# A change to a kernel

A Trainium2 kernel in raw Bass. Each change is traced through the code before it is run; then its result is given, and at the end why.

## The inputs

From the reference program:

~~~python
D_MODEL = 1024
BATCH = 1
SEQ = 256
DEPTH = 1
DN_HEADS = 4
DN_HEAD_DIM = 128
DN_WIDTH = DN_HEADS * DN_HEAD_DIM
DN_CONV = 4
DN_CHUNK = 64
MB_HEADS = 8
MB_HEAD_DIM = 64
MB_WIDTH = MB_HEADS * MB_HEAD_DIM
MB_BLOCK = 256
MB_TOPK = 3
MB_QCHUNK = 32
N_BRANCH = 2
IN_COLS = 4 * DN_WIDTH + 2 * DN_HEADS + 4 * MB_WIDTH + N_BRANCH * D_MODEL
NORM_EPS = 1e-6
LRU_W = 256
LRU_BLOCKS = 4
LRU_BLOCK_W = LRU_W // LRU_BLOCKS
LRU_C = 8.0
CONV_W = 4
MLSTM_HEADS = 4
MLSTM_HEAD_DIM = 64
MLSTM_W = MLSTM_HEADS * MLSTM_HEAD_DIM
MLSTM_CHUNK = 64
SB_HEADS = 4
SB_HEAD_DIM = 64
SB_W = SB_HEADS * SB_HEAD_DIM
SB_BLOCK = 128
FF = ((8 * D_MODEL // 3 + 255) // 256) * 256
EPS = 1e-6
SPLIT_SIZES = (LRU_W, LRU_W, 2 * MLSTM_W, MLSTM_W, MLSTM_W, MLSTM_HEADS, MLSTM_HEADS,
               SB_W, SB_W, SB_W, D_MODEL, D_MODEL, D_MODEL)
IN_COLS_2 = sum(SPLIT_SIZES)
GRID_W = 64
N_MEM = 256
HEAD_DIM = 64
NA_HEADS = 6
NA_WIDTH = NA_HEADS * HEAD_DIM
NA_WIN_ROWS = 8
NA_WIN_COLS = 16
def setup_inputs(seed=0):
    out = dict(first_inputs(seed))
    for name, value in second_inputs(seed + 1).items():
        if name != "x":
            out[name + "_2"] = value
    for name, value in third_inputs(seed + 2).items():
        if name != "x":
            out[name + "_3"] = value
    return out
def setup_inputs(seed=0):
    import zlib
    import numpy as np
    out = dict(_drawn_inputs(seed))
    spreads = {}
    factors = {'g_pre': 3.109,
     'g_post': 3.6,
     'dn_norm_g': 3.835,
     'norm_mix_g_2': 2.998,
     'lru_ba_2': 8.0,
     'lru_bx_2': 8.0,
     'mlstm_ig_b_2': 31.297,
     'norm_mix_g_3': 3.825,
     'norm_mem_g_3': 26.001,
     'na_rpb_3': 35.48,
     'rw_mu_w_3': 33.098,
     'rw_w2_3': 8.598,
     'rw_a0_3': 3.324,
     'rw_k_k_3': 43.4,
     'rw_k_a_3': 4.801,
     'rw_ln_g_3': 45.096,
     'rw_ln_b_3': 43.984,
     'norm_ffn_g_3': 23.167,
     'norm_final_g_3': 8.112,
     'norm_ffn_g_2': 5.696}
    for name, (base, spread) in spreads.items():
        noise = np.random.default_rng([zlib.crc32(name.encode()), seed]).standard_normal(out[name].shape)
        drawn = base * np.exp(spread * noise) if base else spread * noise
        out[name] = jnp.asarray(drawn.astype(out[name].dtype))
    for name, factor in factors.items():
        out[name] = (out[name] * factor).astype(out[name].dtype)
    return out
~~~

## The kernel

This version passes the check below. Parts that the changes do not touch are left out, as marked.

~~~python
from collections import Counter
from contextlib import ExitStack
import concourse.bass as bass
from concourse import mybir
import numpy as np
F32 = mybir.dt.float32
ALU = mybir.AluOpType
ACT = mybir.ActivationFunctionType
AX_X = mybir.AxisListType.X
P = 128
S = 256
TT = S // P
D = 1024
DC = D // P
BANK = 512
TILE = 512
RING = 6
SLOT = DC * TILE
# ... lines 19 to 34 left out
EXP, CAP, EFF = 16, 2 * S // 16, 2 * D
# ... lines 36 to 81 left out
    at, places = 0, {}
# ... lines 83 to 86 left out
PARAM_ROWS = {
# ... lines 88 to 104 left out
class Chip:
    def __init__(self, nc, ctx, ins):
        self.nc, self.ins = nc, ins
# ... lines 108 to 111 left out
        self.ring = sb("ring", RING * SLOT)
# ... lines 113 to 127 left out
        self.ps = ctx.enter_context(nc.psum_tensor("ps", [P, 8, BANK], F32))
# ... lines 129 to 134 left out
        self.w_landed = [sem(f"w_landed{u}") for u in range(RING)]
        self.tile_done = [sem(f"tile_done{u}") for u in range(RING)]
        self.psum_free = [sem(f"psum_free{u}") for u in range(2)]
        self.tiles = [0] * RING
# ... lines 139 to 145 left out
        self.count = {"products": 0, "vectors": 0, "activations": 0, "pools": 0, "loads": 0}
# ... lines 147 to 165 left out
        at = TT * 3840 - (of - n) * DC * S
# ... lines 167 to 170 left out
    def slot(self, slot, width):
        return self.ring[:, slot * SLOT:(slot + 1) * SLOT].rearrange("p (c n) -> p c n", n=width)
    def const(self, name):
        at, n = self.places[name]
        return self.constants[:, at:at + n]
    def col(self, name, n=0):
        group, row, _, _, _ = PARAM_ROWS[name]
# ... lines 178 to 185 left out
        self.k, self.at, self.end = k, first_slot * SLOT, RING * SLOT
# ... lines 187 to 195 left out
def issue(k, sp, loads):
    for slot, before, dst, src in loads:
        sp.wait_ge(k.tile_done[slot], before + 1)
        sp.dma_start(dst, src).then_inc(k.w_landed[slot], 16)
# ... lines 200 to 206 left out
class Stream:
# ... lines 208 to 210 left out
            n = part["tiles"]
# ... lines 212 to 226 left out
    def ahead(self):
# ... lines 228 to 233 left out
def project(k, hT, stream, narrow=None, vector=None, between=None, sync=None, gpsimd=None, ahead=()):
# ... lines 235 to 247 left out
    def _(sp):
# ... lines 249 to 251 left out
        for n, part in enumerate(stream.parts):
            beside(n, "sync", sp)
            def load(i, u, slot):
                dst, src = stream.tile(part, 2 * i + u, slot)
                sp.wait_ge(k.tile_done[slot], i + (part["start"][slot] + 1))
                sp.dma_start(dst, src).then_inc(k.w_landed[slot], 16)
            each_tile(sp, part["tiles"], part["first_slot"], load, skip=part["skip"])
        issue(k, sp, ahead)
    @block.tensor
    def _(pe):
        k.wait_finished(pe, "vector", "scalar", "gpsimd")
        for index, part in enumerate(stream.parts):
            if narrow and index == 1:
                w, out, n, landed = narrow
                pe.wait_ge(k.late_landed, landed)
# ... lines 267 to 274 left out
            def multiply(i, u, slot):
                wt = k.ring[:, slot * SLOT:(slot + 1) * SLOT].rearrange("p (c n) -> p c n", n=TILE)
                pe.wait_ge(k.w_landed[slot], i * 16 + 16 * (part["start"][slot] + 1))
# ... lines 278 to 289 left out
                last.then_inc(k.tile_done[slot], 1)
            each_tile(pe, part["tiles"], part["first_slot"], multiply)
# ... lines 292 to 294 left out
    def _(act):
        k.wait_finished(act, "tensor", "vector", "gpsimd")
        for index, part in enumerate(stream.parts):
# ... lines 298 to 302 left out
            def copy(i, u, slot):
                act.wait_ge(k.tile_done[slot], i + (part["start"][slot] + 2))
# ... lines 305 to 308 left out
            each_tile(act, part["tiles"], part["first_slot"], copy)
# ... lines 310 to 325 left out
    first, n = part["first_slot"], part["tiles"]
    for slot, m in ((first, (n + 1) // 2), (1 - first, n // 2)):
# ... lines 328 to 347 left out
def tok_part(k, w, col, width, tiles, rows, at, func=ACT.Copy):
    return {"w": columns(w, col, width), "width": width, "tiles": tiles, "channel_major": False,
            "out": to_tok(k, rows, at, width), "func": func}
def gate_part(k, w, col, tiles, gate, chunk=0):
# ... lines 352 to 354 left out
class Merge:
# ... lines 356 to 365 left out
        for half in range(2):
# ... lines 367 to 372 left out
        self.before = self.STEPS if earlier else Counter()
# ... lines 374 to 380 left out
    def wait_out(self, k, engine, t, h):
        if (t, h) == (1, 1):
            slot, before = self.out[1]
            engine.wait_ge(k.tile_done[slot], before + 2)
        else:
            engine.wait_ge(self.out_done, self.before["out_done"] + 2 * t + h + 1)
def branch_products(k, pe, m):
    nc = k.nc
    for i, (p, b) in enumerate(m.order):
        br = m.branches[b]
        if p == 0:
            if "landed" in br:
                pe.wait_ge(br["landed"], 16)
            else:
                pe.wait_ge(k.w_landed[br["slot"]], 16 * (br["before"] + 1))
# ... lines 396 to 402 left out
        if m.ends_tile(p, b):
            last.then_inc(k.tile_done[br["slot"]], 1)
        else:
            last.then_inc(m.branch_done, 1)
def merge_branches(k, dve, m):
    nc = k.nc
    done = 0
    for i, (p, b) in enumerate(m.order):
        br = m.branches[b]
        pair = slice(2 * p, 2 * p + 2)
        if m.ends_tile(p, b):
            dve.wait_ge(k.tile_done[br["slot"]], br["before"] + 2)
# ... lines 415 to 419 left out
        if b == 0:
            nc.vector.tensor_tensor(m.mixed[:, pair, :], sums, gate, ALU.mult).then_inc(m.branch_read, 1)
# ... lines 422 to 429 left out
def output_product(k, pe, m, t, h, c):
    if (t, h) == (0, 0) and c % 2 == 0:
        pe.wait_ge(m.merged, m.before["merged"] + c // 2 + 1)
    slot, before = m.out[c // 4]
    if (t, h) == (0, 0) and c % 4 == 0:
        pe.wait_ge(k.w_landed[slot], 16 * (before + 1))
    product = k.nc.tensor.matmul(k.ps[:, 4 + 2 * t + h, :], m.mixed[:, c, t * P:(t + 1) * P], k.slot(slot, D)[:, c % 4, h * BANK:(h + 1) * BANK],
                                 start=c == 0, stop=c == DC - 1)
    if (t, h) == (1, 1) and c % 4 == 3:
        product.then_inc(k.tile_done[slot], 1)
# ... lines 440 to 444 left out
        last = k.nc.tensor.transpose(k.ps[:, 4 + 2 * t + c // 4, c % 4 * P:(c % 4 + 1) * P], m.rows[:, t, c * P:(c + 1) * P], k.const("ident"))
# ... lines 446 to 450 left out
        last = k.nc.scalar.activation(k.hT[:, c, t * P:(t + 1) * P], k.ps[:, 4 + 2 * t, c * P:(c + 1) * P], ACT.Copy, scale=gain(c))
# ... lines 452 to 455 left out
        last = k.nc.vector.tensor_scalar(k.hT[:, c, t * P:(t + 1) * P], k.ps[:, 5 + 2 * t, (c - DC // 2) * P:(c - DC // 2 + 1) * P], gain(c), None, ALU.mult)
# ... lines 457 to 459 left out
        self.sums, self.half, self.root, self.rstd = [k.stat[:, 8 * n:8 * n + 8] for n in range(4)]
# ... lines 461 to 464 left out
def first_merge(k, m, tiles, ahead):
# ... lines 466 to 482 left out
        issue(k, sp, [tile["load"] for tile in tiles])
# ... lines 484 to 486 left out
    def _(pe):
# ... lines 488 to 507 left out
        for tile in tiles:
            pe.wait_ge(k.w_landed[tile["slot"]], 16 * (tile["before"] + 1))
# ... lines 510 to 518 left out
        project_rows(mixed_tile, 2, 1, range(DC)).then_inc(k.tile_done[mixed_tile["slot"]], 1)
        project_rows(narrow_tile, 3, 1, range(DC)).then_inc(k.tile_done[narrow_tile["slot"]], 1)
# ... lines 521 to 543 left out
    def _(act):
# ... lines 545 to 568 left out
        for t in range(TT):
            if t == 0:
                act.wait_ge(first_done, 1)
            else:
                act.wait_ge(k.tile_done[mixed_tile["slot"]], mixed_tile["before"] + 2)
# ... lines 574 to 576 left out
            else:
                act.wait_ge(k.tile_done[narrow_tile["slot"]], narrow_tile["before"] + 2)
# ... lines 579 to 610 left out
class GateFill:
    UNITS = 2
    def __init__(self, k, name, tiles, first_slot=None):
        self.tiles, self.loads = [], []
# ... lines 615 to 623 left out
    def products(self, k, pe):
        for i, (slot, before, gate) in enumerate(self.tiles):
            pe.wait_ge(k.w_landed[slot], 16 * (before + 1))
            w = k.slot(slot, TILE)
            for n in range(TILE // P):
# ... lines 629 to 631 left out
                for c in range(DC):
# ... lines 633 to 636 left out
                    elif c == DC - 1 and n == 3:
                        product.then_inc(k.tile_done[slot], 1)
                    yield
    def copy(self, k, act, unit):
        slot, before, gate = self.tiles[unit // 2]
        if unit % 2 == 0:
            act.wait_ge(self.done, unit // 2 + 1)
        else:
            act.wait_ge(k.tile_done[slot], before + 2)
        pair = slice(unit % 2 * 2, unit % 2 * 2 + 2)
        k.nc.scalar.activation(gate[:, pair, :], k.ps[:, unit % 4, :].rearrange("p (c s) -> p c s", s=S), ACT.Sigmoid).then_inc(self.read, 1)
# ... lines 648 to 656 left out
        before = 4 * (n - 1)
# ... lines 658 to 667 left out
    before = 4 * 5
# ... lines 669 to 684 left out
    def sums(bank, at=0):
        return k.ps[:, bank, at:at + 256].rearrange("p (m n) -> p m n", m=4)
    for n in range(1, 6):
        before = 4 * (n - 1)
# ... lines 689 to 695 left out
    before = 4 * 5
# ... lines 697 to 719 left out
    for half in range(2):
# ... lines 721 to 726 left out
    ins = k.ins
    early, late = [(k.constants[:, 0:EARLY_CONSTANTS], ins["constants"][:, 0:EARLY_CONSTANTS])], []
    for name, (g, row, n, at, m) in PARAM_ROWS.items():
# ... lines 730 to 740 left out
def head(k, x, ahead):
# ... lines 742 to 769 left out
    def _(sp):
        k.wait_finished(sp, "tensor", "vector", "scalar", "gpsimd")
        for u in MOD_ORDER:
            sp.dma_start(k.slot(u, TILE), columns(k.ins["w_ada"], 0, TILE)(u)).then_inc(k.w_landed[u], 16)
        issue(k, sp, ahead)
    @block.tensor
    def _(pe):
        k.wait_finished(pe, "vector", "scalar", "gpsimd")
        for u in range(RING):
            pe.sem_inc(k.tile_done[u], 1)
# ... lines 780 to 796 left out
        for at, u in enumerate(MOD_ORDER):
            pe.wait_ge(k.w_landed[u], 16)
            modulation_products(k, cw, k.slot(u, TILE), u).then_inc(k.tile_done[u], 1)
# ... lines 800 to 808 left out
    def _(act):
        k.wait_finished(act, "tensor", "vector", "gpsimd")
        for u in range(2):
            act.sem_inc(k.psum_free[u], 1)
# ... lines 813 to 817 left out
        group, row, n, _, _ = PARAM_ROWS["c"]
        nc.scalar.activation(cw, along(k.cols[:, group, row:row + n], CAP), ACT.Silu).then_inc(k.activations, 1)
# ... lines 820 to 825 left out
        for u in MOD_ORDER[0::2]:
            act.wait_ge(k.tile_done[u], 2)
            nc.scalar.copy(rows[:, u * TILE:(u + 1) * TILE], k.ps[:, u, :]).then_inc(k.activations, 1)
# ... lines 829 to 834 left out
    def _(dve):
# ... lines 836 to 841 left out
        for half in range(2):
            u = MOD_ORDER[2 * half + 1]
            dve.wait_ge(k.tile_done[u], 2)
            nc.vector.tensor_copy(rows[:, u * TILE:(u + 1) * TILE], k.ps[:, u, :]).then_inc(k.vectors, 1)
            dve.wait_ge(k.products, ROWS_TURNED[half])
            group, row, n, _, _ = PARAM_ROWS["b_ada"]
            k.vchain(nc.vector.tensor_tensor(both(k.mod[:, 0:2 * DC], half), both(k.ps[:, half_bank[half], 0:2 * DC], half),
                                             both(k.cols[:, group, row:row + 2 * DC], half), ALU.add))
            group, row, n, _, _ = PARAM_ROWS["g_pre"]
# ... lines 851 to 875 left out
def delta_inputs(k, s, parts):
# ... lines 877 to 885 left out
    MAGNITUDE, DECAYS, ROWS, REST, DIAG, SHIFTED, NORMALISED, COPIED = [v0 + n for n in range(1, 9)]
    SOFTPLUS, SQUARES, NORMS, SCALES = [a0 + n for n in range(1, 5)]
# ... lines 888 to 894 left out
    post_gate_landed, post_gate_done = [k.sem(f"post_gate_{what}") for what in ("landed", "done")]
# ... lines 896 to 900 left out
    def vector(dve):
# ... lines 902 to 917 left out
        dve.sem_inc(k.vectors, 1)
# ... lines 919 to 1004 left out
    def pairs(pe):
# ... lines 1006 to 1042 left out
    half = MB_H // 2
# ... lines 1044 to 1318 left out
    tiles = second_layer_first_tiles(k)
# ... lines 1320 to 1338 left out
        self.sp = k.xs[:, :, :].rearrange("p t n -> p (t n)")[:, 0:4 * (S + P)].rearrange("p (h n) -> p h n", h=4)
        self.f, self.mag, self.i, self.b, self.rows = [k.stat[:, 8 * n:8 * n + 8] for n in range(5)]
        self.rate, self.lru_mag = k.stat[:, 64:66], k.stat[:, 66:68]
def lru_and_weights(k, s, parts, out):
    nc = k.nc
    r, i, a, th, h = s.lru
    g, row, n, _, _ = PARAM_ROWS["lru_lambda_2"]
# ... lines 1346 to 1349 left out
    SOFTPLUS, GATES, DECAYS, ROOT, GELU = [a0 + n for n in (1, 2, 3, 4, 5)]
# ... lines 1351 to 1399 left out
    def vector(dve):
# ... lines 1401 to 1408 left out
        dve.sem_inc(k.vectors, 1)
# ... lines 1410 to 1418 left out
        dve.sem_inc(k.vectors, 1)
        dve.wait_ge(k.activations, GATES)
# ... lines 1421 to 1435 left out
        row = k.ps[:, 4:6, :].rearrange("p b (m n) -> p (b m) n", m=2)
# ... lines 1437 to 1446 left out
def memory_and_sticks(k, s, fill, out, yT, m):
# ... lines 1448 to 1460 left out
    def pair(g):
# ... lines 1462 to 1466 left out
    passed, exps, sticks_done, y_copied, y_turned = [k.sem(f"sticks_{what}") for what in ("passed", "exps", "done", "y_copied", "y_turned")]
    block = k.next_stage()
    @block.sync
    def _(sp):
        k.wait_finished(sp, "tensor", "vector", "scalar", "gpsimd")
        issue(k, sp, m.loads[2:3])
        sp.dma_start(*m.loads[1][2:]).then_inc(m.branches[1]["landed"], 16)
# ... lines 1474 to 1476 left out
    def _(pe):
# ... lines 1478 to 1557 left out
        pe.wait_ge(y_copied, 2)
# ... lines 1559 to 1561 left out
    def _(dve):
# ... lines 1563 to 1588 left out
        def read_sticks(g):
            dve.wait_ge(z_done, g + 1)
            k.vchain(nc.vector.tensor_scalar(z[:, pair(g)], k.ps[:, 4 + 2 * g:6 + 2 * g, 0:W], SB_D ** -0.5, None, ALU.mult))
            softplus_vector(k, dve, z[:, pair(g)], mag[:, pair(g)]).then_inc(z_read, 1)
        def keep(g):
# ... lines 1594 to 1596 left out
            nc.vector.tensor_tensor(sp_[:, pair(g), S:W], sp_[:, pair(g), S:W], over(k.const("upper_strict"), 2), ALU.mult).then_inc(inside, 1)
        def pass_on(g):
# ... lines 1599 to 1601 left out
            nc.vector.tensor_tensor(z[:, pair(g), S:W], z[:, pair(g), S:W], over(k.const("neg_not_upper_strict"), 2), ALU.add).then_inc(passed, 1)
        def copy_values(g):
            dve.wait_ge(sticks_done, g + 1)
            nc.vector.tensor_copy(y_s[:, :, g * P:(g + 1) * P], k.ps[:, 4 + 2 * g, 0:S].rearrange("p (t n) -> p t n", t=TT)).then_inc(y_copied, 1)
# ... lines 1606 to 1619 left out
    def _(act):
# ... lines 1621 to 1628 left out
        def softplus(g):
            act.wait_ge(z_read, g + 1)
            softplus_scalar(k, mag[:, pair(g)]).then_inc(kept, 1)
        def exponential(g):
            act.wait_ge(passed, g + 1)
            nc.scalar.activation(z[:, pair(g)], z[:, pair(g)], ACT.Exp).then_inc(exps, 1)
# ... lines 1635 to 1661 left out
def second_merge_and_ffn(k, m, dst, stream, early, ahead):
# ... lines 1663 to 1667 left out
    n_tiles, first, start, free = part["tiles"], part["first_slot"], part["start"], part["copied"]
# ... lines 1669 to 1689 left out
    def opening_done(engine, count):
        engine.wait_ge(k.vectors, v0 + count)
# ... lines 1692 to 1700 left out
    def landed(engine, n):
        engine.wait_ge(k.w_landed[slot_of(n)], 16 * (start[slot_of(n)] + n // 2 + 1))
# ... lines 1703 to 1720 left out
    def _(sp):
# ... lines 1722 to 1724 left out
        for n in range(part["skip"], n_tiles):
            slot = slot_of(n)
            dst_n, src = stream.tile(part, n, slot)
            sp.wait_ge(k.tile_done[slot], start[slot] + n // 2 + 1)
            sp.dma_start(dst_n, src).then_inc(k.w_landed[slot], 16)
# ... lines 1730 to 1732 left out
    def _(pe):
# ... lines 1734 to 1771 left out
        for n in range(n_tiles):
# ... lines 1773 to 1794 left out
            multiply(chain_sums(n), sums[:, 2], weights[:, 2], False, freed=k.tile_done[slot_of(n)]).then_inc(k.products, 1)
# ... lines 1796 to 1895 left out
class FfnOut:
    def __init__(self, k):
        self.tiles, self.loads = [], []
        for slot, first, n in ((2, 0, 4), (3, 4, 4), (4, 8, 4), (5, 12, 4), (0, 16, 4), (1, 20, 2)):
# ... lines 1900 to 1908 left out
        self.before = Counter()
        self.rows = k.xn
    def wait_out(self, k, engine, t, h):
        if (t, h) == (1, 1):
            slot, before, _, _ = self.tiles[3]
            engine.wait_ge(k.tile_done[slot], before + 2)
# ... lines 1915 to 1918 left out
def ffn_out(k, f, act_t, first, ahead):
    nc = k.nc
    st = MergeStats(k)
    at = FFC * S + 2 * BANK
# ... lines 1923 to 1936 left out
    def _(pe):
        k.wait_finished(pe, "vector", "scalar", "gpsimd")
        def product(t, h, c, order):
            slot, before, at_c, n = f.tile_of(c)
            if (t, h) == (0, 0) and c == at_c:
                pe.wait_ge(k.w_landed[slot], 16 * (before + 1))
# ... lines 1943 to 1951 left out
        for c in order[0:16]:
# ... lines 1953 to 1955 left out
            if c == at_c + n - 1 and slot in (0, 1, 2, 3):
                last.then_inc(k.tile_done[slot], 1)
# ... lines 1958 to 1960 left out
        for c in order[16:22]:
# ... lines 1962 to 1964 left out
            if c in (11, 15):
                last.then_inc(k.tile_done[f.tile_of(c)[0]], 1)
# ... lines 1967 to 1971 left out
        pe.wait_ge(k.w_landed[first["slot"]], 16 * (first["before"] + 1))
# ... lines 1973 to 1978 left out
        project_rows(1, 1, range(DC)).then_inc(k.tile_done[first["slot"]], 1)
# ... lines 1980 to 2004 left out
    def _(act):
# ... lines 2006 to 2022 left out
        for t in range(TT):
            if t == 0:
                act.wait_ge(first_done, 1)
            else:
                act.wait_ge(k.tile_done[first["slot"]], first["before"] + 2)
# ... lines 2028 to 2050 left out
def second_layer(k, stream):
# ... lines 2052 to 2055 left out
    project(k, k.hT, stream, ahead=fill.loads[0:2], **beside)
    k.advance(**counts)
    names = ("w_out_lru_2", "w_out_mlstm_2", "w_out_sb_2")
    m = Merge(k, "second", [{"rows": lambda c, n=n: k.chan[:, (0, 4, 6)[n] + c, PAD:PAD + S], "w": k.ins[name][0], "chunks": 2,
                             "gate": k.gates(3, n), **({"at": 2 * D, "landed": k.sem("second_b_landed")} if n == 1 else {})} for n, name in enumerate(names)],
# ... lines 2061 to 2067 left out
    first = third_layer_first_tile(k)
# ... lines 2069 to 2071 left out
def load_bias(k, sp, tiles, landed):
# ... lines 2073 to 2075 left out
    for r in range(n_rows):
        at = GRID * (1 - r % 2)
        for i in range(n_rows):
            first = (NA_ROWS - 1 - r + i) * cols + NA_COLS - 1 - (GRID - 1)
            src = bass.AP(tensor=rpb.tensor, offset=rpb.offset + first, ap=[[1, GRID], [rows * cols, NA_H], [1, GRID]])
            sp.dma_start(tiles[r // 2][at:at + GRID, :, i * GRID:(i + 1) * GRID], src).then_inc(landed, 16)
# ... lines 2082 to 2084 left out
        first = 2 * SLOT
# ... lines 2086 to 2088 left out
        at = first + 8 * n6
# ... lines 2090 to 2104 left out
        at = first + 5 * n6
# ... lines 2106 to 2116 left out
        rest.at = first + 7 * n6
# ... lines 2118 to 2120 left out
        self.sq, self.extra = [rest.take(TT * RW_W).rearrange("p (t n) -> p t n", t=TT) for _ in range(2)]
def mem_rows(k):
    return k.xn[:, :, :].rearrange("p t n -> p (t n)").rearrange("p (c s) -> p c s", s=S)
def rwkv_inputs(k, s, shifted_parts):
# ... lines 2125 to 2132 left out
    LATENT, DECAY_RATES, RATES, NORMS, DECAYS = [a0 + n for n in range(1, 6)]
# ... lines 2134 to 2136 left out
    mem_landed, mem_summed, mem_normed, mem_turned, mem_ready = [k.sem(f"mem_{what}") for what in ("landed", "summed", "normed", "turned", "ready")]
# ... lines 2138 to 2165 left out
    def vector(dve):
# ... lines 2167 to 2186 left out
        dve.sem_inc(k.vectors, 1)
# ... lines 2188 to 2207 left out
        dve.sem_inc(k.vectors, 1)
# ... lines 2209 to 2213 left out
        dve.sem_inc(k.vectors, 1)
# ... lines 2215 to 2221 left out
    def latent(act):
# ... lines 2223 to 2225 left out
        act.sem_inc(k.activations, 1)
# ... lines 2227 to 2256 left out
    def decays(act):
# ... lines 2258 to 2264 left out
        act.sem_inc(k.activations, 1)
# ... lines 2266 to 2272 left out
def rwkv(k, s, fill, out):
# ... lines 2274 to 2373 left out
        before = v0 + 2 * GROUPS * 4
# ... lines 2375 to 2393 left out
        before = p0 + 2 * GROUPS * 4
# ... lines 2395 to 2419 left out
    def _(pe):
        k.wait_finished(pe, "vector", "scalar", "gpsimd")
        for m, (half, t, dc) in enumerate(units):
# ... lines 2423 to 2426 left out
        for m, (half, t, dc) in enumerate(units):
# ... lines 2428 to 2439 left out
        for step in range(STEPS):
# ... lines 2441 to 2459 left out
            for m, (half, t_m, dc) in enumerate(units):
# ... lines 2461 to 2468 left out
    def _(dve):
# ... lines 2470 to 2475 left out
        for step in range(STEPS):
            t, tk = step // 2, rows64(step % 2)
            dve.wait_ge(k.products, p0 + 4 + 3 * step)
            for half in range(2):
                m = slice(12 * half + 6 * t, 12 * half + 6 * t + 6)
# ... lines 2481 to 2487 left out
        for half in range(2):
            m = slice(12 * half, 12 * half + 12)
# ... lines 2490 to 2509 left out
def group_norm_and_attentions(k, s, fill, out, branch_loads):
    nc = k.nc
    y, bonus, gain, offset, sq, extra = s.y, s.bonus, s.gain, s.offset, s.sq, s.extra
# ... lines 2513 to 2519 left out
    y_turned, y_copied, gains_landed = k.sem("third_y_turned"), k.sem("third_y_copied"), k.sem("rwkv_gains_landed")
# ... lines 2521 to 2551 left out
    def _(pe):
# ... lines 2553 to 2643 left out
        pe.wait_ge(y_copied, 1)
# ... lines 2645 to 2653 left out
        pe.wait_ge(y_copied, 2)
# ... lines 2655 to 2659 left out
    def _(dve):
# ... lines 2661 to 2682 left out
        def normalise():
# ... lines 2684 to 2691 left out
            k.vchain(nc.vector.tensor_tensor(y_rw, y_rw, extra, ALU.add))
            nc.vector.tensor_tensor(y_rw, y_rw, rows[:, :, RW_W:2 * RW_W], ALU.mult).then_inc(rw_done, 1)
        def copy_y(n, chunk, chunks):
# ... lines 2695 to 2698 left out
            last.then_inc(y_copied, 1)
# ... lines 2700 to 2704 left out
        nc.vector.tensor_copy(extra, k.ps[:, 6:8, 0:RW_W]).then_inc(rows_read, 1)
# ... lines 2706 to 2775 left out
class Annex:
    def __init__(self, k, tiles):
        chan = k.chan[:, :, :].rearrange("p c s -> p (c s)")[:, 0:SLOT]
        self.places = {6: k.constants[:, LASTING_CONSTANTS:LASTING_CONSTANTS + SLOT], 7: chan, 8: k.tok[:, 0:SLOT], 9: k.tok[:, SLOT:2 * SLOT]}
        beyond = k.chan[:, :, :].rearrange("p c s -> p (c s)")[:, SLOT:SLOT + D]
        self.split = {10: [k.x[:, 0, :], k.x[:, 1, :], beyond, k.tok[:, 2 * SLOT:2 * SLOT + D]]}
        self.held = [*self.places, *self.split]
        self.landed = k.sem("annex_landed")
        self.all_landed = 16 * (len(self.places) + 4 * len(self.split))
        self.done = k.sem("annex_done")
        self.tiles = tiles
    def load(self, sp, q):
        sp.dma_start(self.places[q], self.tiles[q](0)).then_inc(self.landed, 16)
# ... lines 2789 to 2803 stand in the diff
    router_gain = k.cols[:, group, row:row + DC]
    aff = k.stat[:, 76:76 + 2 * EXP].rearrange("p (t e) -> p t e", t=TT)
    pos = k.stat[:, 32:32 + 2 * EXP].rearrange("p (t e) -> p t e", t=TT)
    top, total = k.stat[:, 64:66], k.stat[:, 66:68]
    best = k.stat[0:EXP, 112:120]
    LOGITS, AFFINITY, PLACES, CHOSEN_PLACES, JUNK = 4, 6, 7, 5, 2
    QUARTER, LAST_BANKS = BANK // 2, (7, 3)
    n_tiles = len(tiles)
    base = list(k.tiles)
# ... lines 2813 to 2822 stand in the diff
    act_t = hT[:, 2 * TILE:3 * TILE].rearrange("p (i j n) -> p i j n", i=4, j=4)
    y = xn[:, 0:D]
    rows = xn[0:EXP, 0:4 * S].rearrange("p (n s) -> p n s", s=S)
    work, chosen, number, ones = [rows[:, n, :] for n in range(4)]
    xe = xn[:, D:D + DC * CAP].rearrange("p (c n) -> p c n", c=DC)
    hot_first, hot_next = [xn[:, at:at + TT * CAP].rearrange("p (t n) -> p t n", t=TT) for at in (1280, 1344)]
    copies = xn[:, 1408:1408 + TT * P].rearrange("p (t n) -> p t n", t=TT)
    way = xn[:, 1664:1664 + S]
    picked = k.xs[:, :, :].rearrange("p t (c n) -> p t c n", c=DC)
# ... lines 2832 to 2838 stand in the diff
    y_copied = [k.sem("y_copied0"), k.sem("y_copied1")]
    first_half = k.sem("first_half_of_result")
    stored = k.sem("stored")
    p0, v0, a0 = k.starts()
    ROUTER, SHIFTED, SHARED, CHOSEN, NUMBERED, HOT = v0 + 1, v0 + 1, v0 + 1 + TT, v0 + 2 + 2 * TT, v0 + 3 + 2 * TT, v0 + 4 + 2 * TT
    EXPONENTIAL, LOGIT, AFFINITIES, POSITIONS = a0, p0, p0 + TT, p0 + TT + 1
    CHOSEN_COPIED = a0 + TT + 1
    GAIN, SQUARED = 16 * (k.count["loads"] + 1), CHOSEN_COPIED + 1
# ... lines 2847 to 2850 left out
    gain = annex.places[7][:, 0:D]
    rows_entered = k.sem("residual_rows_entered")
    st = MergeStats(k)
    out_rows = out.rearrange("b (t p) d -> t p (b d)", p=P)
    def ways_added(engine, t, h):
# ... lines 2856 to 2864 stand in the diff
            return
        u, turn_of_ring = ring_place(q, opening)
        engine.wait_ge(k.tile_done[u], e * first + (base[u] + 2 + turn_of_ring))
    block = k.next_stage()
    @block.sync
    def _(sp):
        k.wait_finished(sp, "tensor", "vector", "scalar", "gpsimd")
        issue(k, sp, m.loads[3:])
        issue(k, sp, ahead[0:1])
        annex.load(sp, 6)
        issue(k, sp, ahead[1:4])
        annex.load(sp, 7)
        annex.load_row(sp, 10, 2)
        annex.load_row(sp, 10, 3)
        sp.wait_ge(m.merged, m.before["merged"] + DC // 2)
        annex.load(sp, 8)
        annex.load(sp, 9)
        issue(k, sp, ahead[4:])
        sp.wait_ge(m.normed, m.before["normed"] + TT)
# ... lines 2884 to 2899 stand in the diff
                         tiles[last_down](EXP - 1).rearrange("p (i n) -> p i n", n=D)[:, :, half]).then_inc(landed, 16)
        sp.wait_ge(annex.done, annex.held.index(7) + 1)
        sp.dma_start(gain, k.ins["norm_final_g_3"].partition_broadcast(P)).then_inc(k.loads, 16)
        for t in range(TT):
            sp.wait_ge(k.vectors, NORMED + 2 * t + 2)
# ... lines 2905 to 2908 left out
    def _(pe):
        k.wait_finished(pe, "vector", "scalar", "gpsimd")
        def gather(hot, chunks, bank=GATHERED):
            for c in chunks:
                for t in range(TT):
                    last = nc.tensor.matmul(k.ps[:, bank, c * CAP:(c + 1) * CAP], picked[:, t, c, :], hot[:, t, :], start=t == 0, stop=t == TT - 1)
            return last
# ... lines 2916 to 2920 left out
        def logits(t, chunks, turned):
# ... lines 2922 to 2924 left out
            for c in chunks:
                last = nc.tensor.matmul(k.ps[:, LOGITS + t, 0:EXP], k.hT[:, c, t * P:(t + 1) * P], router[:, c, :], start=c == 0, stop=c == DC - 1)
            if chunks[-1] == DC - 1:
                last.then_inc(k.products, 1)
        def last_product(quarter, c):
# ... lines 2930 to 2933 left out
            if quarter and c % 4 == 3:
                product.then_inc(k.tile_done[slot], 1)
            elif c == DC - 1:
# ... lines 2937 to 2971 left out
        for t in range(TT):
            pe.wait_ge(k.vectors, SHARED + t + 1)
            last = nc.tensor.transpose(k.ps[0:EXP, AFFINITY, t * P:(t + 1) * P], aff[:, t, :], k.const("ident"))
# ... lines 2975 to 2977 left out
        for bank, src, ready in ((CHOSEN_PLACES, chosen, CHOSEN), (PLACES, number, NUMBERED)):
            pe.wait_ge(k.vectors, ready)
            for t in range(TT):
                last = nc.tensor.transpose(k.ps[:, bank, t * EXP:(t + 1) * EXP], src[:, t * P:(t + 1) * P], k.const("ident")[0:EXP, 0:EXP])
            last.then_inc(k.products, 1)
        pe.wait_ge(k.vectors, HOT)
        gather(hot_first, (0,), GATHERED).then_inc(gathered, 1)
        gather(hot_first, (1,), GATHERED - 1).then_inc(gathered, 1)
        for sem in (silu, hidden, turned, *y_copied):
            pe.sem_inc(sem, 1)
        def turn_way(e):
            pe.wait_ge(copies_ready, e + 1)
            for t in range(TT):
                last = nc.tensor.transpose(k.ps[:, GATE, t * P:(t + 1) * P], copies[:, t, :], k.const("ident"))
            last.then_inc(way_turned, 1)
        def slot(q, width, opening):
            if opening and q in annex.places:
                return annex.places[q].rearrange("p (c n) -> p c n", n=width)
            assert not (opening and q in annex.split)
            u = ring_place(q, opening)[0]
            return k.ring[:, u * SLOT:(u + 1) * SLOT].rearrange("p (c n) -> p c n", n=width)
        def down_row(q, i, opening):
            if opening and q in annex.split:
                return annex.split[q][i]
            return slot(q, D, opening)[:, i, :]
        def landed(e, q, opening):
# ... lines 3004 to 3011 stand in the diff
            else:
                product.then_inc(k.tile_done[ring_place(q, opening)[0]], 1)
        def idle_products(bank):
            for _ in range(2):
                nc.tensor.matmul(k.ps[:, bank, :], k.const("ident"), k.xs[:, 0, 0:BANK], start=True, stop=True)
# ... lines 3017 to 3019 left out
        def down_products(e, j, h, opening):
            for i in range(4):
                last = nc.tensor.matmul(k.ps[32 * i:32 * i + 32, Y + h, :], act_t[:, i, j, :],
                                        down_row(2 * GATES + j, i, opening)[:, h * BANK:(h + 1) * BANK], start=j == 0, stop=j == NJ - 1)
            if (j, h) == (NJ - 1, 0):
                last.then_inc(first_half, 1)
            return last
        def last_tile_and_ways(e):
            j = NJ - 1
            landed(e, last_down, False)
            down_products(e, j, 0, False)
            pe.wait_ge(way_ready, e + 1)
            pe.wait_ge(y_copied[0], e + 2)
            ways(e, 0, 0)
            pe.wait_ge(last_half_landed, 16)
            release(down_products(e, j, 1, False), last_down, False)
            ways(e, 0, 1)
# ... lines 3037 to 3073 stand in the diff
            for i in range(4):
                last = nc.tensor.transpose(k.ps[:, TURNED, i * P:(i + 1) * P], hidden_rows[:, i::4], k.const("ident"))
            last.then_inc(turned, 1)
            turn_way(e)
            pe.wait_ge(act_ready, e + 1)
            pe.wait_ge(y_copied[1], e + 1)
            for j in range(NJ - 1 if closing else NJ):
                q = 2 * GATES + j
                landed(e, q, opening)
                for h in range(2):
                    if j == 0 and h == 1 and not closing and not opening:
                        pe.wait_ge(xe_ready, e + GATES + 2)
                    last = down_products(e, j, h, opening)
                release(last, q, opening)
                if closing:
                    idle_products(UP)
                if opening:
                    if j == 0:
                        pe.wait_ge(hot_ready, 1)
                    last = gather(hot_next, (2 * j, 2 * j + 1), UP)
                    if j == NJ - 1:
                        last.then_inc(gathered, 1)
            if closing:
# ... lines 3097 to 3099 left out
            for h in range(2):
                pe.wait_ge(y_copied[h], e + 2)
                for t in range(TT):
                    ways(e, h, t)
        expert(0, opening=True)
        with pe.Fori(1, EXP - 1) as e:
            expert(e)
        expert(EXP - 1, closing=True)
        k.finish(pe, "tensor")
    @block.scalar
# ... lines 3110 to 3116 stand in the diff
            act.wait_ge(turned, e + 2)
            nc.scalar.copy(act_t.rearrange("p i j n -> p (i j n)"), k.ps[:, TURNED, :]).then_inc(act_ready, 1)
        def result(e, opening=False):
            act.wait_ge(first_half, e + 1)
            nc.scalar.copy(y[:, 0:BANK], k.ps[:, Y, :]).then_inc(y_copied[0], 1)
# ... lines 3122 to 3128 left out
        nc.scalar.copy(pos, k.ps[:, CHOSEN_PLACES, 0:2 * EXP].rearrange("p (t e) -> p t e", t=TT)).then_inc(k.activations, 1)
# ... lines 3130 to 3132 left out
        with act.Fori(1, EXP) as e:
# ... lines 3134 to 3137 left out
        for h in range(2):
            for t in range(TT):
                ways_added(act, t, h)
                square = nc.scalar.activation(k.ps[:, GATE, :], k.ps[:, 2 * t + h, :], ACT.Square, accum_out=st.sums[:, 2 * t + h:2 * t + h + 1])
# ... lines 3142 to 3153 left out
    def _(dve):
        k.wait_finished(dve, "tensor", "scalar", "gpsimd")
        def tokens(n, chunks=slice(0, DC), bank=GATHERED):
            dve.wait_ge(gathered, n + 1)
            rows = k.ps[:, bank, 0:DC * CAP].rearrange("p (c n) -> p c n", c=DC)
            nc.vector.tensor_tensor(xe[:, chunks, :], rows[:, chunks, :], along(k.row_gain[:, chunks], CAP), ALU.mult).then_inc(xe_ready, 1)
        def way_back(e):
            dve.wait_ge(way_turned, e + 1)
            nc.vector.tensor_copy(way, k.ps[:, GATE, 0:S]).then_inc(way_ready, 1)
        def up(e, opening=False):
            dve.wait_ge(silu, e + 2)
            dve.wait_ge(turned, e + 1)
            tile_is_done(dve, e, last_up, opening)
            nc.vector.tensor_tensor(hidden_rows, gated, k.ps[:, UP, :], ALU.mult).then_inc(hidden, 1)
        def result(e, opening=False):
            tile_is_done(dve, e, last_down, opening)
            nc.vector.tensor_copy(y[:, BANK:D], k.ps[:, Y + 1, :]).then_inc(y_copied[1], 1)
# ... lines 3171 to 3173 left out
        def add_quarter(quarter):
            if quarter:
                slot, prior = m.out[1]
                dve.wait_ge(k.tile_done[slot], prior + 2)
# ... lines 3178 to 3185 left out
        def shift(t):
            sums = k.ps[:, LOGITS + t, 0:EXP]
# ... lines 3188 to 3197 left out
        def hot(e, dst, sem):
            if not isinstance(e, int) or e > 1:
                dve.wait_ge(copies_ready, e)
            return nc.vector.tensor_tensor(dst, over(k.const("slot_number"), TT), pos[:, :, bass.ds(e, 1)].broadcast_to([P, TT, CAP]), ALU.is_equal).then_inc(sem, 1)
        def four_copies(e, src):
            for t in range(TT):
                last = nc.vector.tensor_tensor(copies[:, t, :].rearrange("p (i n) -> p i n", i=4), over(src[:, t, :], 4),
                                               aff[:, t, bass.ds(e, 1)].unsqueeze(2).broadcast_to([P, 4, CAP]), ALU.mult)
            last.then_inc(copies_ready, 1)
        nc.vector.tensor_tensor(router, router, along(router_gain, EXP), ALU.mult).then_inc(k.vectors, 1)
# ... lines 3208 to 3225 left out
        for n in range(CAP // 8):
            src = k.ps[0:EXP, AFFINITY, 0:S] if n == 0 else work
# ... lines 3228 to 3234 left out
        k.vchain(nc.vector.tensor_tensor(pos, pos, k.ps[:, PLACES, 0:2 * EXP].rearrange("p (t e) -> p t e", t=TT), ALU.mult))
        hot(0, hot_first, k.vectors)
        hot(1, hot_next, hot_ready)
        tokens(0, slice(0, 1))
        tokens(1, slice(1, 2), GATHERED - 1)
        dve.wait_ge(hot_ready, 1)
        four_copies(0, hot_first)
        tokens(2, slice(2, 4))
        tokens(3, slice(4, 6), GATHERED - 1)
        tokens(4, slice(6, 8))
        up(0, True)
        way_back(0)
        four_copies(1, hot_next)
        tokens(GATES + 1, bank=UP)
        hot(2, hot_next, hot_ready)
        result(0, True)
        with dve.Fori(1, EXP - 2) as e:
            up(e)
            tokens(e + GATES + 1)
            way_back(e)
            four_copies(e + 1, hot_next)
            hot(e + 2, hot_next, hot_ready)
            result(e)
        up(EXP - 2)
        tokens(EXP - 2 + GATES + 1)
        way_back(EXP - 2)
        four_copies(EXP - 1, hot_next)
        result(EXP - 2)
        up(EXP - 1)
        way_back(EXP - 1)
        result(EXP - 1)
# ... lines 3266 to 3275 left out
    for u in range(RING):
        k.tiles[u] += first * EXP
def third_layer_first_tile(k):
    slot, width = 2, NA_H * HD
    before = k.claim(slot)
    w = k.ins["w_in_3"][0, :, 2 * width:3 * width].rearrange("(c p) n -> p c n", p=P)
    return {"slot": slot, "before": before, "width": width, "load": (slot, before, k.slot(slot, TILE)[:, :, 0:width], w)}
def third_layer_stream(k):
# ... lines 3284 to 3290 left out
    return Stream(k, [
# ... lines 3292 to 3294 left out
        *[gate_part(k, w, 2816 + n * TILE, 1, k.gates(3, n // 2), n % 2 * 4) for n in range(2)],
# ... lines 3296 to 3300 left out
def third_layer(k, stream, out):
# ... lines 3302 to 3306 left out
    fill = GateFill(k, "third_gates", [(w[0, :, 2816 + n * TILE:2816 + (n + 1) * TILE], k.gates(3, n // 2)[:, n % 2 * 4:n % 2 * 4 + 4, :]) for n in range(2, 6)],
                    first_slot=0)
    rwkv(k, s, fill, k.xn)
    m = Merge(k, "third", [
        {"rows": lambda c: k.chan[:, c, PAD:PAD + S], "w": k.ins["w_branch_na_3"][0], "chunks": 3, "gate": k.gates(3, 0)},
        {"rows": lambda c: k.chan[:, 6 + c, PAD:PAD + S], "w": k.ins["w_branch_rw_3"][0], "chunks": 3, "gate": k.gates(3, 1)},
# ... lines 3313 to 3322 stand in the diff
        with nc.Block() as block:
            k.block = block
            second = first_layer(k, x)
            third = second_layer(k, second)
            third_layer(k, third, out)
# ... lines 3328 to 3339 left out
~~~

## The check

Each version is built for the chip and then run in the instruction-level simulator with its race detector on. The run must end, and the outputs must be finite and agree with the reference within bounds. A version can fail by a data race, a semaphore race, a deadlock, NaN or inf, wrong values, a read of memory that it has not written, or a refusal by the build. The simulator fills memory that was never written with NaN and refuses most reads of bytes that still belong to an earlier tile.

## Change 1, to the kernel above

~~~diff
--- before.py
+++ after.py
@@ -2789,15 +2789,19 @@
     def load_row(self, sp, q, i):
         sp.dma_start(self.split[q][i], self.tiles[q](0)[:, i * D:(i + 1) * D]).then_inc(self.landed, 16)
 def expert_tiles(k):
-    def rows_in(name, n):
-        return lambda e: k.ins[name][0, bass.ds(e, 1), :, :].rearrange("a (p c) n -> p (a c n)", p=P)[:, n * SLOT:(n + 1) * SLOT]
-    def rows_down(j):
-        return lambda e: k.ins["w_exp_down_3"][0, bass.ds(e, 1), j * TILE:(j + 1) * TILE, :].rearrange("a (p i) n -> p (a i n)", p=P)
-    tiles = []
+    def rows_in(name, n, count=1):
+        return lambda e: k.ins[name][0, bass.ds(e, 1), :, :].rearrange("a (p c) n -> p (a c n)", p=P)[:, n * SLOT:(n + count) * SLOT]
+    def rows_down(j, count=1):
+        pair = slice(j // 2 * 2 * TILE, (j // 2 + 1) * 2 * TILE)
+        return lambda e: k.ins["w_exp_down_3"][0, bass.ds(e, 1), pair, :].rearrange("a (p i) n -> p (a i n)", p=P)[:, j % 2 * SLOT:(j % 2 + count) * SLOT]
+    tiles, pairs = [], []
     for n in range(DC // 2):
         tiles += [rows_in("w_exp_gate_3", n), rows_in("w_exp_up_3", n)]
-    return tiles + [rows_down(j) for j in range(EFF // TILE)]
-def third_merge_and_experts(k, m, ahead, tiles, annex, out):
+        if n % 2 == 0:
+            pairs += [rows_in("w_exp_gate_3", n, 2), rows_in("w_exp_up_3", n, 2)]
+    tiles += [rows_down(j) for j in range(EFF // TILE)]
+    return tiles, pairs + [rows_down(j, 2) for j in range(0, EFF // TILE, 2)]
+def third_merge_and_experts(k, m, ahead, tiles, pairs, annex, out):
     nc = k.nc
     router = k.narrow_w[:, 128:256].rearrange("p (c n) -> p c n", n=EXP)
     group, row = PARAM_ROWS["norm_ffn_g_3"][0:2]
@@ -2813,10 +2817,19 @@
     first = n_tiles // RING
     extra = len(annex.held)
     refills = k.sem("refills")
-    def load(sp, e, q, u, before):
-        sp.wait_ge(k.tile_done[u], before)
+    def wait_released(sp, e, at):
+        u = ring_slot(at)
+        sp.wait_ge(k.tile_done[u], e * first + (base[u] + 1 + at // RING))
+    def load(sp, e, q, at, by):
+        wait_released(sp, by, at)
+        u = ring_slot(at)
+        sp.dma_start(k.ring[:, u * SLOT:(u + 1) * SLOT], tiles[q](e)).then_inc(k.w_landed[u], 16)
+    def load_pair(sp, e, q, at, by):
+        wait_released(sp, by, at)
+        wait_released(sp, by, at + 1)
+        u = ring_slot(at)
         sp.sem_inc(refills, 1)
-        sp.dma_start(k.ring[:, u * SLOT:(u + 1) * SLOT], tiles[q](e)).then_inc(k.w_landed[u], 16)
+        sp.dma_start(k.ring[:, u * SLOT:(u + 2) * SLOT], pairs[q // 2](e)).then_inc(k.w_landed[u], 16)
     hT = k.hT[:, :, :].rearrange("p c s -> p (c s)")
     xn = k.xn[:, :, :].rearrange("p t n -> p (t n)")
     gated, hidden_rows = hT[:, 0:TILE], hT[:, TILE:2 * TILE]
@@ -2832,7 +2845,7 @@
     GATE, UP, TURNED, Y = 4, 5, 6, 6
     GATHERED = Y + 1
     GATES, NJ = DC // 2, EFF // TILE
-    last_gate, last_up, last_down = 2 * GATES - 2, 2 * GATES - 1, n_tiles - 1
+    last_gate, last_up, last_down = {True: 2 * GATES - 2, False: 2 * GATES - 3}, 2 * GATES - 1, n_tiles - 1
     xe_ready = k.sem("expert_tokens_ready")
     way_ready, way_used = k.sem("way_back_ready"), k.sem("way_back_used")
     silu, hidden, turned, act_ready = k.sem("silu"), k.sem("hidden"), k.sem("turned"), k.sem("act_ready")
@@ -2856,9 +2869,11 @@
         engine.wait_ge(way_used, 2 * TT * (EXP - 1) + TT * h + t + 1)
     gathered, hot_ready = k.sem("tokens_gathered"), k.sem("tokens_hot_ready")
     copies_ready, way_turned = k.sem("ways_copies_ready"), k.sem("ways_turned")
+    def ring_slot(at):
+        return (at + 1) % RING
     def ring_place(q, opening):
         at = q if opening and q < RING else q - extra
-        return at % RING, at // RING
+        return ring_slot(at), at // RING
     def tile_is_done(engine, e, q, opening=False):
         if opening and q in annex.held:
             engine.wait_ge(annex.done, annex.held.index(q) + 1)
@@ -2884,16 +2899,16 @@
         for t in range(TT):
             sp.wait_ge(rows_entered, t + 1)
             annex.load_row(sp, 10, t)
-        with sp.Fori(0, EXP - 1) as e:
-            for at in range(RING, n_tiles + RING):
-                u, q = at % RING, at + extra
-                load(sp, e if q < n_tiles else e + 1, q % n_tiles, u, e * first + (base[u] + 1 + at // RING))
-        for at in range(RING, n_tiles - extra - 1):
-            u = at % RING
-            load(sp, EXP - 1, at + extra, u, (EXP - 1) * first + base[u] + 1 + at // RING)
-        at = n_tiles - extra - 1
-        u = at % RING
-        sp.wait_ge(k.tile_done[u], (EXP - 1) * first + base[u] + 1 + at // RING)
+        load(sp, 0, last_down, n_tiles - extra - 1, 0)
+        with sp.Fori(0, EXP - 2) as e:
+            for q in range(0, n_tiles, 2):
+                load_pair(sp, e + 1, q, n_tiles - extra + q, e)
+        for q in range(0, n_tiles - 2, 2):
+            load_pair(sp, EXP - 1, q, n_tiles - extra + q, EXP - 2)
+        at = n_tiles - extra + last_down
+        load(sp, EXP - 1, last_down - 1, at - 1, EXP - 2)
+        wait_released(sp, EXP - 2, at)
+        u = ring_slot(at)
         for h, landed in enumerate((k.w_landed[u], last_half_landed)):
             half = slice(h * BANK, (h + 1) * BANK)
             sp.dma_start(k.ring[:, u * SLOT:(u + 1) * SLOT].rearrange("p (i n) -> p i n", n=D)[:, :, half],
@@ -3004,8 +3019,12 @@
             if opening and q in annex.held:
                 pe.wait_ge(annex.landed, annex.all_landed)
                 return
+            if in_pair(e, q, opening):
+                q -= q % 2
             u, turn_of_ring = ring_place(q, opening)
             pe.wait_ge(k.w_landed[u], e * (16 * first) + 16 * (base[u] + 1 + turn_of_ring))
+        def in_pair(e, q, opening):
+            return not opening and not (isinstance(e, int) and e == EXP - 1 and q >= last_down - 1)
         def release(product, q, opening):
             if opening and q in annex.held:
                 product.then_inc(annex.done, 1)
@@ -3037,37 +3056,40 @@
             pe.wait_ge(y_copied[1], e + 2)
             for t in range(TT):
                 ways(e, 1, t)
+        def hidden_block(j, bank):
+            return k.ps[32 * j:32 * j + 32, bank, :].rearrange("n (p i) -> n p i", i=4)
+        def hidden_columns(row, j):
+            return row.rearrange("p (pair r half i) -> p pair half r i", pair=NJ // 2, half=2, i=4)[:, j // 2, j % 2, :, :]
         def expert(e, opening=False, closing=False):
-            for n in range(GATES):
-                if opening and n:
+            for q in range(2 * GATES):
+                g, n = (q % 2, q // 2) if opening else (q // 2 % 2, q // 4 * 2 + q % 2)
+                bank = (GATE, UP)[g]
+                if opening and n and g == 0:
                     pe.wait_ge(xe_ready, n + 2)
-                elif n == 0 and not opening:
+                elif q == 0 and not opening:
                     pe.wait_ge(xe_ready, e + (GATES + 1))
-                for g, bank in enumerate((GATE, UP)):
-                    q = 2 * n + g
-                    if n == 0:
-                        pe.wait_ge((silu, hidden)[g], e + 1)
-                    landed(e, q, opening)
-                    for cc in range(2):
-                        if opening and q == 0:
-                            pe.wait_ge(xe_ready, cc + 1)
-                        for j in range(NJ):
-                            last = nc.tensor.matmul(k.ps[32 * j:32 * j + 32, bank, :], xe[:, 2 * n + cc, :],
-                                                    slot(q, EFF, opening)[:, cc, j * TILE:(j + 1) * TILE],
-                                                    start=n == 0 and cc == 0, stop=n == GATES - 1 and cc == 1)
-                    release(last, q, opening)
-                    if closing and n >= GATES // 2:
-                        if q == GATES:
-                            pe.wait_ge(y_copied[1], e + 1)
-                        idle_products(GATHERED)
-                    if opening and g == 0 and n < GATES - 1:
-                        gather(hot_first, (2 * n + 2, 2 * n + 3), GATHERED - n % 2).then_inc(gathered, 1)
-                if not opening and not closing:
-                    if n == 0:
+                if n == 0:
+                    pe.wait_ge((silu, hidden)[g], e + 1)
+                landed(e, q, opening)
+                for cc in range(2):
+                    if opening and q == 0:
+                        pe.wait_ge(xe_ready, cc + 1)
+                    for j in range(NJ):
+                        last = nc.tensor.matmul(hidden_block(j, bank), xe[:, 2 * n + cc, :], hidden_columns(slot(q, EFF, opening)[:, cc, :], j),
+                                                start=n == 0 and cc == 0, stop=n == GATES - 1 and cc == 1)
+                release(last, q, opening)
+                if closing and q >= GATES:
+                    if q == GATES:
+                        pe.wait_ge(y_copied[1], e + 1)
+                    idle_products(GATHERED)
+                if opening and g == 0 and n < GATES - 1:
+                    gather(hot_first, (2 * n + 2, 2 * n + 3), GATHERED - n % 2).then_inc(gathered, 1)
+                if q % 2 and not opening and not closing:
+                    if q == 1:
                         pe.wait_ge(hot_ready, e + 1)
                         pe.wait_ge(y_copied[1], e + 1)
-                    last = gather(hot_next, (2 * n, 2 * n + 1))
-                    if n == GATES - 1:
+                    last = gather(hot_next, (q - 1, q))
+                    if q == 2 * GATES - 1:
                         last.then_inc(gathered, 1)
             pe.wait_ge(hidden, e + 2)
             pe.wait_ge(y_copied[0], e + 1)
@@ -3110,7 +3132,7 @@
     def _(act):
         k.wait_finished(act, "tensor", "vector", "gpsimd")
         def gate(e, opening=False):
-            tile_is_done(act, e, last_gate, opening)
+            tile_is_done(act, e, last_gate[opening], opening)
             act.wait_ge(hidden, e + 1)
             nc.scalar.activation(gated, k.ps[:, GATE, :], ACT.Silu).then_inc(silu, 1)
         def down(e):
@@ -3313,10 +3335,10 @@
         {"rows": lambda c: k.chan[:, 3 + c, PAD:PAD + S], "w": k.ins["w_branch_mem_3"][0], "chunks": 2, "gate": k.gates(3, 2)},
     ], k.ins["w_out_3"][0], slots=(2, 0, 3, 1, 4), earlier=k.merge)
     group_norm_and_attentions(k, s, fill, k.xn, m.loads)
-    tiles = expert_tiles(k)
+    tiles, pairs = expert_tiles(k)
     annex = Annex(k, tiles)
-    ahead = [(u, k.tiles[u], k.slot(u, TILE).rearrange("p c n -> p (c n)"), tiles[u](0)) for u in (5, 2, 0, 3, 1, 4)]
-    third_merge_and_experts(k, m, ahead, tiles, annex, out)
+    ahead = [(u, k.tiles[u], k.slot(u, TILE).rearrange("p c n -> p (c n)"), tiles[(u - 1) % RING](0)) for u in (5, 2, 0, 3, 1, 4)]
+    third_merge_and_experts(k, m, ahead, tiles, pairs, annex, out)
 def program(nc, x, ins, out):
     with ExitStack() as ctx:
         k = Chip(nc, ctx, ins)
~~~

### Trace

1. The diff, in order.
 - `expert_tiles`: adds `pairs` of two SLOTs, and `rows_down` now takes rows in groups of 1024.
 - `load`/`load_pair`/`wait_released`: touch `tile_done`, `w_landed`, `refills` and the ring.
 - `last_gate` becomes a dict.
 - `ring_slot(at) = (at+1) % RING`.
 - The sync queue's load order and trip counts.
 - `landed` and `in_pair`: touch `w_landed`.
 - `expert`: tile order, column views, and waits on `silu`, `hidden`, `hot_ready` and `y_copied`, with banks 4, 5 and 7.
 - `gate`: the index of its tile.
 - The `ahead` mapping and the call.

2. Constants. DC=8, GATES=4, EFF=2048, NJ=4, so n_tiles=12, last_down=11, first=2. The annex holds tiles 6 to 10, so extra=5. SLOT is 4096 elements.

3. Do the opening tiles stand where they are read? `ahead` puts `tiles[(u - 1) % RING]` in slot u: slot 1 has q0, 2 has q1, 3 has q2, 4 has q3, 5 has q4, 0 has q5. `ring_place(q, True)` gives (q+1)%6 with turn 0, the same map. Tile 11 has at=6, slot 1, turn 1. `load(sp, 0, last_down, 6, 0)` waits for `tile_done[1]` >= base+2. That is the initial 1 plus q0's release, and its landing takes `w_landed[1]` to 16*(base+2), which the opening `landed` asks for. Consistent.

4. Are paired slots adjacent and inside the ring? For even q, at=7+q and the slot is (q+2)%6: 2, 4, 0, 2, 4, 0. The write covers u and u+1, at most slots 4 and 5. No wrap past the ring.

5. Are both slots free before a pair is written? At e=0, q=0 has at=7 and 8: `tile_done[2]` and `tile_done[3]` >= base+2, met by opening q1 and q2. At q=4, at=11 and 12: slot 0 wants base+2 (opening q5) and slot 1 wants base+3 (opening q11). Both follow the last reader. A middle trip adds 2 per expert to each slot's wait, and each slot is released twice per expert. Closes.

6. Does the pair contain the right data? `pairs` is gate 0-1, up 0-1, gate 2-3, up 2-3, down 0-1, down 2-3, indexed by q//2. In `expert`, non-opening q=0..7 gives (g,n) = (0,0),(0,1),(1,0),(1,1),(0,2),(0,3),(1,2),(1,3). It matches, with last gate 5 and last up 7. Opening keeps the alternation, with last gate 6 and last up 7.

7. Does the new down row order match the hidden columns? Partition p, half h, element i of a pair holds row 1024*pair + 8p + 4h + i. `hidden_columns` views a row as (pair r half i) and takes 1024*pair + 8r + 4h + i. The PSUM block stores r*4+i, and `hidden_rows[:, i::4]` transposes r onto partitions. They agree. The output is 32 partitions by 512 fp32, one bank, and contiguous. The moving read has 16-byte runs of fp32 in SBUF, and its later dims stay within a row, as the Trainium skill's SBUF page requires.

8. Are the bank waits retained in the new order? GATE's first write (q=0) waits for `silu`, and UP's first write (q=2, n=0, g=1) waits for `hidden`. The gather into bank 7 runs at odd q, chunks (q-1,q), after `hot_ready` and `y_copied[1]` at q=1, and ends at q=7 with one `gathered`. Closing idles start at q=4 after `y_copied[1]`. Closes.

9. Who increments `w_landed`? `load_pair` has `.then_inc(k.w_landed[u], 16)` with u even only. For paired tiles `landed` does `q -= q % 2`, so it reads the even slot. Expert 1, q=0: at=-5, slot 2, turn -1, wait 32+16*base = 16*(base+2); opening q1 gave base+1 and the pair gives base+2. q=6: at=1, slot 2, wait 16*(base+3); the second pair gives it. Closes for experts 1 to 14.

10. Expert 15, q=10, is not a pair: `q >= last_down - 1`. Its load is at=17, slot 0. Slot 0's counts in units of 16 past base: 1 for the opening, 28 for two pairs in each of experts 1 to 14, 1 for expert 15's q=4 pair, 1 for this single, 31 in all. The wait is 15*32 + 16*(base+1), which is 31. Met.

11. Expert 15, q=11: is its wait met as well? The load is at=18, u=(19)%6=1. Its release wait is 28+base+1+3 = base+32 on `tile_done[1]`. Releases past base: initial 1, opening 2, 28 for experts 1 to 14, and expert 15's q5, making 32. The load issues. Its first half does then_inc on `w_landed[1]`, the second on `last_half_landed`.

12. What does the tensor queue ask? `last_tile_and_ways` runs `landed(e, last_down, False)`. `in_pair` is False for q=11 at int e=15, so q stays 11, at=6, slot 1, turn 1. The wait is `w_landed[1]` >= 480 + 16*(base[1]+2) = 16*(base[1]+32).

13. How many increments has `w_landed[1]`? The opening q0 gives 1 and the opening q11 gives 2. Every later fill of slot 1 until the final one is the second half of a pair at u=0 (q=4 and q=10), which increments `w_landed[0]`. These are 28 fills in experts 1 to 14 and one in expert 15, none counted on slot 1. The final half-load gives 3. The total is 16*(base+3) against 16*(base+32), a shortage of 29 times 16.

14. Could something else raise it? `refills` is a different semaphore. Base counts are a snapshot taken before the stage, and `k.tiles` changes only after the loop. Left-out lines are untouched and served a version in which each load raised its own slot's semaphore. The call of `last_tile_and_ways` itself stands in left-out lines 3097 to 3099 of the closing branch; it is the one function that consumes `last_half_landed`, and `range(NJ-1 if closing ...)` leaves tile 11 to it. With the old code the count did reach base+32, since slot 1 was raised twice per expert.

15. Consequence. The tensor queue halts before the last expert's last down product. `first_half` does not advance, so scalar's result copy and `y_copied[0]` stop, and then the final ways and the store. Nothing there raises `w_landed[1]`.

16. Weighing. Data layout, slot reuse and bank order trace clean, and no race comes earlier. The unmet wait in expert 15 holds on every schedule, so the run is expected to stop there without ending.

Verdict before the run: it deadlocks (chance of passing: 3 in 100).

### Result

The version deadlocked.

~~~text
DeadlockException: Deadlock detected!
simulate(): machine quiescent with 23 timeline(s) still parked — deadlock:
  The program has branches, so an instruction said to be still to come may never run.
  Core 0: PE is stuck at I-7649 (Matmult, kernel.py:3041): w_landed1 (Sem104) is 496 and must be >= 960. Everything found on this core that adds to it has run; SP I-6976 (DMACopy, kernel.py:2914) is the last in program order.
  Core 0: ACT is stuck at I-7723 (TensorCopy, kernel.py:3143): first_half_of_result (Sem248) is 15 and must be >= 16. PE I-7652 (Matmult, kernel.py:3041) would add 1, but comes 3 instructions after I-7649, where PE is stuck.
  Core 0: PL is stuck at I-8002 (EventSemaphore): barrier_Pool_Activation_PE_DVE_SP_gather (Sem96) is 0 and must be >= 4. SP I-7999 (Drain, just after kernel.py:2921) would add 1
~~~

## Trying a fix

Step 13 found this fault. PE's Matmult I-7649 needs `w_landed1` at 960, which is 16*(28+32) with base 28; the counter rests at 496, which is 16*(28+3). The closing wait must count only slot 1's own increments, without altering `landed` for tile 10.

~~~diff
--- before.py
+++ after.py
@@ -3046,5 +3046,6 @@
         def last_tile_and_ways(e):
             j = NJ - 1
-            landed(e, last_down, False)
+            u, turn_of_ring = ring_place(last_down, False)
+            pe.wait_ge(k.w_landed[u], 16 * (base[u] + 2 + turn_of_ring))
             down_products(e, j, 0, False)
             pe.wait_ge(way_ready, e + 1)
~~~

The new wait asks slot 1 for 16*(28+3) = 496, which only the first half of the final load reaches, since the opening leaves 480. The parked product then runs, `first_half` reaches 16, and `tile_done[1]` reaches the base+33 that vector wants. The other paired waits recount exactly. The tail was never run, so a hidden race there, or wrong values from the permuted rows, remains the risk, though both trace clean. Chance of passing: 91 in 100.

The patched version passed the check.

The run confirms that the closing wait was the only thing parking PE, and the check finds no race or wrong value behind it; the patched version was not run on a chip. The patch cures the fault: PE still waits for the landing of the final load's first half, and no overlap or part of the change is given up. `landed` itself could hold the same count in a branch for that tile.

## Why change 1 failed

The deciding rule is the code's own count: a wait must not ask for more than every increment that can come. In the kernel before the change every load raised its own slot's semaphore, so the formula in `landed` held for the last tile as well. A chip would hang too (not run); the Trainium skill's page "Debugging Trainium Hangs" names unsatisfiable semaphore waits as a usual cause.

The trace in hindsight. Steps 12 and 13 decided it, and the patched version's pass bears them out. One remark is false. Step 14: "With the old code the count did reach base+32, since slot 1 was raised twice per expert". There tile 11 stood at 6 % RING, slot 0. Slot 0 reached base+32 (2 opening fills and 30 more), while slot 1 reached base+31 (1 and 30). The forecast does not rest on it. Step 14 also placed the call of `last_tile_and_ways` in left-out lines; the message confirms PE stuck at a down product, and step 15's halted `first_half` at 15.

To carry over. When one DMA comes to fill two ring slots but raises one slot's semaphore, recount every remaining single-slot wait on the other slot, above all in the peeled last iteration, against the increments that slot still receives.
